# A change to a kernel

A Trainium2 kernel in raw Bass. Each change is traced through the code before it is run; then its result is given, and at the end why.

## The inputs

From the reference program:

~~~python
D_MODEL = 1024
BATCH = 1
SEQ = 1024
DEPTH = 1
DEC_BATCH = 8
DEC_SEQ = 1
PAST_LEN = 8192
PAGE_SIZE = 128
EPS = 1e-6
POOL_GROUPS = 4
POOL_IN = D_MODEL // 2
POOL_GC = POOL_IN // POOL_GROUPS
POOL_OUT_GC = D_MODEL // POOL_GROUPS
POOL_WINDOWS = (2, 4, 8, 16)
POOL_HIST = max(POOL_WINDOWS) - 1
RET_HEADS = 4
RET_DK = D_MODEL // 8
RET_DV = D_MODEL // RET_HEADS
RET_CHUNK = 128
ROPE_BASE = 10000.0
N_GROUPS = 4
EXPERTS_PER_GROUP = 8
N_EXPERTS = N_GROUPS * EXPERTS_PER_GROUP
TOP_K_EXPERT = 2
D_EXPERT = D_MODEL // 4
MOE_BLOCK = 128
QK_W = RET_HEADS * RET_DK
V_W = RET_HEADS * RET_DV
IN_SPLITS = (POOL_IN, POOL_IN + QK_W, POOL_IN + 2 * QK_W, POOL_IN + 2 * QK_W + V_W, POOL_IN + 2 * QK_W + V_W + D_MODEL)
IN_WIDTH = POOL_IN + 2 * QK_W + V_W + 2 * D_MODEL
kernel_name = 'hybrid_pool_retention_hmoe_step'
_drawn_inputs = setup_inputs
def setup_inputs(seed: int = 0) -> dict:
    key = jax.random.key(seed)
    ks = jax.random.split(key, 18)
    def nrm(k, shape, scale):
        return jax.random.normal(k, shape, jnp.float32) * scale
    return {
        'x_prompt': nrm(ks[0], (BATCH, SEQ, D_MODEL), 1.0),
        'x_sample': nrm(ks[1], (DEC_BATCH, DEC_SEQ, D_MODEL), 1.0),
        'state_pool': nrm(ks[2], (DEPTH, DEC_BATCH, POOL_HIST, POOL_IN), 1.0),
        'state_ret': nrm(ks[3], (DEPTH, DEC_BATCH, RET_HEADS, RET_DK, RET_DV), 0.5),
        'g_mix': 1.0 + nrm(ks[4], (DEPTH, D_MODEL), 0.05),
        'w_in': nrm(ks[5], (DEPTH, D_MODEL, IN_WIDTH), D_MODEL ** -0.5),
        'w_pool': nrm(ks[6], (DEPTH, POOL_GROUPS, POOL_GC, POOL_OUT_GC), POOL_GC ** -0.5),
        'pool_scale': 1.0 + nrm(ks[7], (DEPTH, D_MODEL), 0.1),
        'ret_gn': 1.0 + nrm(ks[8], (DEPTH, D_MODEL), 0.05),
        'w_out': nrm(ks[9], (DEPTH, D_MODEL, D_MODEL), D_MODEL ** -0.5),
        'g_ffn': 1.0 + nrm(ks[10], (DEPTH, D_MODEL), 0.05),
        'w_grp': nrm(ks[11], (DEPTH, D_MODEL, N_GROUPS), D_MODEL ** -0.5),
        'w_exp': nrm(ks[12], (DEPTH, D_MODEL, N_GROUPS, EXPERTS_PER_GROUP), D_MODEL ** -0.5),
        'w1': nrm(ks[13], (DEPTH, N_EXPERTS, D_MODEL, D_EXPERT), D_MODEL ** -0.5),
        'w3': nrm(ks[14], (DEPTH, N_EXPERTS, D_MODEL, D_EXPERT), D_MODEL ** -0.5),
        'w2': nrm(ks[15], (DEPTH, N_EXPERTS, D_EXPERT, D_MODEL), D_EXPERT ** -0.5),
        'g_final': 1.0 + nrm(ks[16], (D_MODEL,), 0.05),
    }
def setup_inputs(seed=0):
    import zlib
    import numpy as np
    out = dict(_drawn_inputs(seed))
    spreads = {}
    factors = {}
    for name, (base, spread) in spreads.items():
        noise = np.random.default_rng([zlib.crc32(name.encode()), seed]).standard_normal(out[name].shape)
        drawn = base * np.exp(spread * noise) if base else spread * noise
        out[name] = __import__('jax').numpy.asarray(drawn.astype(out[name].dtype))
    for name, factor in factors.items():
        out[name] = (out[name] * factor).astype(out[name].dtype)
    return out
~~~

## The kernel

This version passes the check below. Parts that the changes do not touch are left out, as marked.

~~~python
from contextlib import ExitStack
import numpy as np
import concourse.bass as bass
from concourse import mybir
F32 = mybir.dt.float32
F32R = mybir.dt.float32r
BF16 = mybir.dt.bfloat16
I32 = mybir.dt.int32
U32 = mybir.dt.uint32
ALU = mybir.AluOpType
ACT = mybir.ActivationFunctionType
AX = mybir.AxisListType.X
P = 128
D = 1024
KT = D // P
SEQ, NB, NTOK = 1024, 8, 1032
NT = 9
CH = SEQ // P
# ... lines 19 to 24 left out
LAST = NTOK - P
Q3 = 96
NE, EPG, FE = 32, 8, 256
SPILL = 16
HELD = 3
SR, SC = 8 * NB, D // 8
NBLK = NE + SPILL
SLOTS = 4
# ... lines 33 to 37 left out
def shape_constants():
    half = P // 2
    freqs = (10000.0 ** (-np.arange(half, dtype=np.float64) / half)).astype(np.float32)
    pos = np.concatenate([np.arange(SEQ), np.full(NB, PAST)]).astype(np.float32)
    ang = (pos[:, None] * freqs[None, :]).astype(np.float32).astype(np.float64)
    cs = np.zeros((P, 2, NTOK), np.float32)
# ... lines 44 to 64 left out
    m[:, IDENT:IDENT + P] = np.eye(P)
# ... lines 66 to 74 left out
    m[:, LIVE:LIVE + 2 * NT] = np.repeat(tok < NTOK, 2, axis=1)
    m[:, QMASK:QMASK + NB * 32] = (np.arange(32)[None, :] == 24 + np.arange(NB)[:, None]).reshape(1, -1)
    m[:, KMASK:KMASK + NB] = i[:, None] % 32 == 24 + np.arange(NB)[None, :]
    return cs, hc, m
IDENT, BEFORE, ONES, PLACE = 0, P, 2 * P, 3 * P
# ... lines 80 to 85 left out
KMASK = QMASK + NB * 32
IOTA = KMASK + NB
MISC = IOTA + SPILL + 4
class Region:
    def __init__(self, nc, start, size):
        self.nc, self.at, self.end, self.where = nc, start, start + size, {}
    def place(self, name, shape, dtype):
        t = self.nc.alloc_sbuf_tensor_at(name, list(shape), dtype, offset=self.at)
        self.where[name] = self.at
        self.at += -(-int(np.prod(shape[1:])) * 4 // 32) * 32
        assert self.at <= self.end, (name, self.at - self.end)
# ... lines 97 to 100 left out
    def do(self, ins):
        ins.then_inc(self.sem, 1)
        self.n += 1
        self.eng.wait_ge(self.sem, self.base + self.n)
        if self.carrier is not None:
            self.eng.sem_inc(self.carrier, 1)
# ... lines 107 to 118 left out
    steps.do(eng.scalar_tensor_tensor(out=t, in0=mean, scalar=EPS, in1=y, op0=ALU.add, op1=ALU.mult))
    steps.do(eng.scalar_tensor_tensor(out=t, in0=t, scalar=-0.5, in1=y, op0=ALU.mult, op1=ALU.mult))
# ... lines 121 to 124 left out
def step_kernel(nc, x_prompt, x_sample, state_pool, state_ret, g_mix, w_in, w_pool, pool_scale, ret_gn,
# ... lines 126 to 131 left out
    mixed_d = nc.dram_tensor("mixed_d", [NTOK, D], F32).ap()
    h2_d = nc.dram_tensor("h2_d", [NTOK, D], F32).ap()
    sum_d = nc.dram_tensor("sum_d", [NTOK, D], F32).ap()
    with ExitStack() as ctx:
        def sem(name):
            return ctx.enter_context(nc.semaphore(name))
        banks = [ctx.enter_context(nc.psum_tensor(f"bank{i}", [P, 512], F32)) for i in range(8)]
# ... lines 139 to 142 left out
        misc = whole.place("misc", [P, MISC], F32)
# ... lines 144 to 146 left out
        hT = [whole.place(n, [P, KT, NTOK], F32R) for n in ("hT_hi", "hT_lo")]
# ... lines 148 to 151 left out
        wvg_raw = nc.alloc_sbuf_tensor_at("wvg_raw", [P, 3, KT, DV], F32, offset=at_vg)
# ... lines 153 to 160 left out
        rb = Region(nc, at_small, whole.end - at_small)
        cs = rb.place("cs", [P, 2, NTOK], F32)
# ... lines 163 to 165 left out
        qT = rb.place("qT", [P, NTOK], F32)
        kT = rb.place("kT", [P, NTOK], F32)
# ... lines 168 to 171 left out
        wp_raw = nc.alloc_sbuf_tensor_at("wp_raw", [P, DV], F32, offset=rb.where["qx0"])
# ... lines 173 to 183 left out
        qm = rb.place("qm", [P, NB, 32], F32)
        ps32 = rb.place("ps32", [P, 32], F32)
        hist = nc.alloc_sbuf_tensor_at("hist", [P, P], F32, offset=rb.where["scm1"])
        kblk = nc.alloc_sbuf_tensor_at("kblk", [P, NB, P], F32R, offset=rb.where["line2"])
        kw = nc.alloc_sbuf_tensor_at("kw", [P, P], F32, offset=rb.where["line2"])
        ks = nc.alloc_sbuf_tensor_at("ks", [P, P], F32R, offset=rb.where["kz0"])
        vs = nc.alloc_sbuf_tensor_at("vs", [P, DV], F32R, offset=rb.where["v0"])
        rot = nc.alloc_sbuf_tensor_at("rot", [P, TC], F32, offset=rb.where["line2"])
        rh = Region(nc, at_hT, 2 * KT * NTOK * 4)
# ... lines 193 to 195 left out
        mi = [nc.alloc_sbuf_tensor_at("mixed_in0", [P, D], F32, offset=at_raw),
# ... lines 197 to 199 left out
        rc = Region(nc, at_small, whole.end - at_small)
        xr = [rc.place(f"x_again{i}", [P, D], F32) for i in range(2)]
        wo_raw = [nc.alloc_sbuf_tensor_at(f"wo_raw{k}", [P, D], F32, offset=at) for k, at in zip(range(3, KT), [
# ... lines 203 to 208 left out
        slot_hot = nc.alloc_sbuf_tensor_at("slot_hot", [P, NT, 2, P], BF16, offset=rc.at)
# ... lines 210 to 214 left out
        planes = nc.alloc_sbuf_tensor_at("planes", [P, NT, 2, 2, NE], BF16, offset=rc.at)
# ... lines 216 to 220 left out
        idx_tok = rc.place("idx_tok", [P, NBLK], I32)
# ... lines 222 to 227 left out
        w_bf = nc.alloc_sbuf_tensor_at("w_bf", [P, 2 * NT], BF16, offset=rc.at)
# ... lines 229 to 231 left out
        both_b = nc.alloc_sbuf_tensor_at("both_b", [P, NT, NE], BF16, offset=rc.at)
        rc.at += NT * NE * 2
        before_b = nc.alloc_sbuf_tensor_at("before_b", [P, NT + 1, NE], BF16, offset=rc.at)
        rc.at += (NT + 1) * NE * 2
        count_b = nc.alloc_sbuf_tensor_at("count_b", [P, 2, P], BF16, offset=rc.at)
        rc.at += 2 * P * 2
        assert rc.at <= whole.end
# ... lines 239 to 241 left out
        for i in range(SLOTS):
# ... lines 243 to 245 left out
            w13_lo.append(nc.alloc_sbuf_tensor_at(f"w13_lo{i}", [P, 2, KT, FE], F32R, offset=r.where[f"w13_{i}"]))
            w2_lo.append(nc.alloc_sbuf_tensor_at(f"w2_lo{i}", [P, 2, D], F32R, offset=r.where[f"w2_{i}"]))
# ... lines 248 to 253 left out
        ov_hot = nc.alloc_sbuf_tensor_at("ov_hot", [P, 2 * NT, P], BF16, offset=rs_.at)
        rs_.at += 2 * NT * P * 2
        ov_planes = nc.alloc_sbuf_tensor_at("ov_planes", [P, 2 * NT, 6 * SPILL], BF16, offset=rs_.at)
        rs_.at += 2 * NT * 6 * SPILL * 2
        assert rs_.at <= rs_.end
        rr = Region(nc, at_rest, at_hT + 2 * KT * NTOK * 4 - at_rest)
        w13_hi = rr.place("w13_hi", [P, KT, 2, FE], F32R)
        w2_hi = rr.place("w2_hi", [P, 4, 512], F32R)
        rx = Region(nc, at_small, whole.end - at_small)
        xg = [(rx if i < SLOTS - 1 else ry).place(f"xg{i}", [P, D], F32) for i in range(SLOTS)]
# ... lines 264 to 270 left out
        w_planes = nc.alloc_sbuf_tensor_at("w_planes", [P, 2 * NT, 3, NE], BF16, offset=rx.where["y1"])
# ... lines 272 to 275 left out
        held = rc.place("held", [P, 2 * NT], F32)
        held_rows = rc.place("held_rows", [P, NT], F32)
        row_pair = rc.place("row_pair", [P, NT], I32)
        row_held = rc.place("row_held", [P, NT], I32)
        assert rc.at <= whole.end
        fin = nc.alloc_sbuf_tensor_at("fin", [P, NT, D], F32, offset=at_W)
        assert at_W + NT * D * 4 <= rm.where["w2_1"]
        at_s = at_W + CH * D * 4
        fin_s = nc.alloc_sbuf_tensor_at("fin_s", [SR, SC], F32, offset=at_s)
# ... lines 285 to 290 stand in the diff
        LOGIT, TABLE, TOTAL = 0, 128, 320
        GROUP = 3 * P
        FIRST = [(j, tc) for tc in range(3) for j in range(3)]
        def group_cols(g):
            return slice(g * GROUP, min((g + 1) * GROUP, NTOK))
# ... lines 296 to 300 left out
        ident = misc[:, IDENT:IDENT + P]
# ... lines 302 to 304 left out
        def sample_cols(which):
            at = 88 + 32 * which
            return hs[:, at:at + HSTEP * KT].rearrange("p (k n) -> p k n", k=KT)[:, :, 0:NB]
# ... lines 308 to 310 left out
        rows_in = [sem(f"rows_in{t}") for t in range(NT)]
        raw_in = [sem(f"raw_in{i}") for i in range(3)]
        misc_in = sem("misc_in")
        gains_in = sem("gains_in")
# ... lines 315 to 329 left out
        y_out, z_out = sem("y_out"), sem("z_out")
        mix_out = [sem(f"mixed_out{i}") for i in range(2)]
        by_pe = {n: sem(n) for n in (
            "xt_mm", "g_col_mm", "uqk_mm", "g_mm", "v_mm", "kt_mm", "sc_mm", "o_mm", "kv_mm", "skv_mm", "so_mm",
            "ht_mm", "ut_mm", "ct_mm", "w_mm", "w_half_mm", "wo_used", "t2_mm", "l_mm", "count_mm", "list_mm",
# ... lines 335 to 340 left out
        by_dve = {n: sem(n) for n in (
# ... lines 342 to 345 left out
            "y_done", "z_done", "rows_known")}
# ... lines 347 to 350 left out
        S = {**by_pe, **by_act, **by_dve, **by_pool, **by_sp}
# ... lines 352 to 357 left out
        def after(n):
            return max(n, 0) + 1 if isinstance(n, int) else n + 1
        def carried(eng, who):
            eng.sem_inc(carrier[who], 1)
# ... lines 362 to 383 left out
        def first_tile(eng, t):
            eng.dma_start(xall[:, t, :], x_p[t * P:(t + 1) * P, :]).then_inc(rows_in[t], 16)
# ... lines 386 to 449 left out
        SUMS = [16 * len(range(i, NE - HELD, 2)) for i in range(2)]
# ... lines 451 to 457 left out
        def spilled(eng, step, build=None, end=None):
            eng.wait_ge(S["spill_known"], after(1))
            many = eng.value_load(spill[0:1, 2 * SPILL:2 * SPILL + 1], min_val=0, max_val=SPILL)
            with eng.If(many > 0):
                if build is not None:
                    build()
                eng.wait_ge(S["spill_built"], after(1))
                with eng.Fori(0, SPILL) as i:
                    live = eng.value_load(spill[0:1, bass.ds(i, 1)], min_val=0, max_val=1)
                    with eng.If(live > 0):
                        step(NE + i, i)
                    eng.nop()
                if end is not None:
                    end()
                eng.nop()
        def held_in(t):
            n = OVER.index(t)
# ... lines 475 to 483 stand in the diff
            return fin_s[:, :] if ORDER[n] == CH else fin[:, ORDER[n], :]
        def gain_of(n):
            return gfin_s[:, :] if ORDER[n] == CH else gfin_b[:, :]
        def rows_of(n):
            return slice(0, SR if ORDER[n] == CH else P)
        def halves_of(n):
            return (slice(0, 512), slice(512, D)) if n == NT - 1 else (slice(0, SC if ORDER[n] == CH else D),)
        def squares_before(b):
            return SQ3 + b + (b > 1)
        def in_parts(rows):
            return rows.rearrange("r (i c) -> (r i) c", c=SC)
# ... lines 495 to 498 left out
        def load_mixed(sp, t):
# ... lines 500 to 503 left out
            if t == CH:
                sp.dma_start(mi[s][0:NB, :], mixed_d[SEQ:NTOK, :]).then_inc(mi_in[s], 16)
            else:
                sp.dma_start(mi[s][:, :], mixed_d[t * P:(t + 1) * P, :]).then_inc(mi_in[s], 16)
        def load_x(sp, t):
# ... lines 509 to 513 left out
            if t == CH:
                sp.dma_start(xr[s][0:NB, :], x_s).then_inc(xr_in[s], 16)
# ... lines 516 to 534 left out
        def router_loads(sp):
            sp.wait_ge(S["skv_mm"], after(4 * H))
            sp.dma_start(gffn_b[:, :], g_ffn[0:1, :].to_broadcast([P, D])).then_inc(route_in, 16)
# ... lines 538 to 541 left out
        def stage_c_sp(sp):
# ... lines 543 to 546 left out
            def weights(b, s, g):
# ... lines 548 to 555 left out
                else:
                    sp.wait_ge(S["up_used"], after(KT * (b - SLOTS + 1)))
                    if not isinstance(b, int):
                        carried(sp, "sp")
# ... lines 560 to 562 left out
                if not is_first(b, SLOTS + 1):
                    sp.wait_ge(S["down_used"], after(4 * (b - SLOTS)))
                    if not isinstance(b, int):
                        carried(sp, "sp")
                down_weights(sp, expert_of((s - 1) % ROUND, g - (s == 0)), (s - 1) % SLOTS)
            sp.dma_start(gfin_b[:, :], g_final.unsqueeze(0).to_broadcast([P, D])).then_inc(gains_in, 16)
# ... lines 569 to 571 left out
            def more(b, i):
                sp.wait_ge(S["down_used"], after(4 * b))
                carried(sp, "sp")
                e = sp.value_load(spill[0:1, bass.ds(i + SPILL, 1)], min_val=0, max_val=NE - 1)
                up_weights(sp, e, 0)
                down_weights(sp, e, 0)
# ... lines 578 to 599 stand in the diff
                    sp.wait_ge(S["y_done"], after(n + 1 + half.start // 512))
                    sp.dma_start(dst[:, half], tile_of(n)[:, half]).then_inc(y_out, 16)
            sp.wait_ge(y_out, 16 * (NT + 1))
        def turned_mixed(t, b):
            return banks[5 if t == 0 and b == 1 else b][:, :]
# ... lines 605 to 611 left out
        def stage_c_act(act):
            def x2_first_half(t):
                act.wait_ge(S["t2_mm"], after(2 * t + 1))
                act.wait_ge(S["l_mm"], after(t - 1))
# ... lines 616 to 704 left out
            def held_read():
                act.wait_ge(S["z_done"], after(HELD))
                act.sem_inc(S["y_ev"], 4)
            def more(b, i):
# ... lines 709 to 719 left out
                y_out_of_psum(b, 0)
            spilled(act, more, held_read)
            act.activation(small[:, EPSC + 1:EPSC + 2], small[:, EPSC:EPSC + 1], ACT.Sqrt)
            for n in range(NT):
                r, t = rows_of(n), ORDER[n]
# ... lines 725 to 736 stand in the diff
                        act.wait_ge(S["sq_done"], after(squares_before(b)))
                        root_of_means(act, a, b).then_inc(S["root_done"], 1)
        def three(pe, out, lhs, rhs, first, last):
            pe.matmul(out, lhs[0], rhs[0], start=first, stop=False)
            pe.matmul(out, lhs[0], rhs[1], start=False, stop=False)
# ... lines 742 to 756 left out
        def stage_c_pe(pe, last_samples):
# ... lines 758 to 794 left out
            def router(t):
# ... lines 796 to 804 left out
                mm.then_inc(S["l_mm"], 1)
# ... lines 806 to 874 left out
            def idle_products(n, bank):
                for i in range(n):
                    pe.matmul(bank[:, 0:2 * P], ident, misc[:, 0:2 * P], start=True, stop=True)
            idle_products(6, banks[3])
            def spill_list():
# ... lines 880 to 884 left out
            def x_over(b, slot, used):
                pe.wait_ge(xg_in[slot], 16 * used)
                view = xg[slot][:, :].rearrange("p (d k) -> p k d", k=KT)
# ... lines 888 to 946 left out
            def more(b, i):
                x_over(b, 0, MAIN_USES[0] + i + 1)
                up(b, 0, 0)
                a_over(b, 0)
                down(b, 0, 0)
            def spill_start():
                pe.wait_ge(S["y_ev"], after(2 * NE))
# ... lines 954 to 959 stand in the diff
        def low_mixed(dve, t):
            s = t % 2
            for b in range(2):
                dve.wait_ge(S["m_hi"], after(2 * t + b + 1))
                at = (slice(None), slice(4 * b, 4 * b + 4), slice(None))
# ... lines 965 to 967 left out
        def low_samples(dve):
            for b in range(2):
# ... lines 970 to 972 left out
                dve.tensor_tensor(own[:, :, 32:32 + NB], turned_b[:, :, 0:NB], own[:, :, 0:NB], ALU.subtract)\
                    .then_inc(S["m_lo"], 1)
        def stage_c_dve(dve, front, finish_samples, finish_samples_rest):
            steps = front
            do = steps.do
            rev4 = misc[:, REV + 4:REV + 8]
            iota, place = misc[:, IOTA:IOTA + SPILL + 4], misc[:, PLACE:PLACE + P]
            goh, eq4, le = pick_s[:, 0:4], pick_s[:, 4:8], pick_s[:, 8:16]
            top8, hots, at8 = pick_s[:, 16:24], pick_s[:, 24:40], pick_s[:, 40:48].bitcast(U32)
            def along(v, n):
                return v.unsqueeze(2).to_broadcast([P, v.shape[1], n])
            def x2_second_half(t):
                dve.wait_ge(S["t2_mm"], after(2 * t + 2))
                dve.wait_ge(S["l_mm"], after(t - 1))
# ... lines 987 to 1012 left out
            def picks(t):
# ... lines 1014 to 1016 left out
                dve.wait_ge(S["l_mm"], after(t + 1))
                do(first_of(lg[:, 0:4], top, eq4, rev4, rank, goh))
                live = misc[:, LIVE + 2 * t:LIVE + 2 * t + 1]
# ... lines 1020 to 1025 left out
                do(dve.tensor_tensor(hots.rearrange("p (j e) -> p j e", j=2), along(at8[:, 0:2], 8),
                                     iota[:, 0:8].unsqueeze(1).to_broadcast([P, 2, 8]), ALU.is_equal))
                if t == CH:
                    do(dve.tensor_scalar(goh, goh, live, None, ALU.mult))
                do(dve.tensor_tensor(chosen[:, 2 * t:2 * t + 2, :].rearrange("p j (g e) -> p j g e", g=4),
                                     goh.unsqueeze(1).unsqueeze(3).to_broadcast([P, 2, 4, 8]),
                                     hots.rearrange("p (j e) -> p j e", j=2).unsqueeze(2).to_broadcast([P, 2, 4, 8]),
# ... lines 1033 to 1035 left out
                dve.tensor_tensor(planes[:, t, 0, :, :], chosen[:, 2 * t:2 * t + 2, :],
                                  along(misc[:, PAIR:PAIR + 2], NE), ALU.mult)
# ... lines 1038 to 1047 left out
            def places(t):
# ... lines 1049 to 1051 left out
                do(dve.tensor_tensor(tmp_pos[:, :, :], chosen[:, 2 * t:2 * t + 2, :],
                                     banks[7][:, at:at + NE].unsqueeze(1).to_broadcast([P, 2, NE]), ALU.mult))
# ... lines 1054 to 1065 left out
            def add_x_samples(n):
# ... lines 1067 to 1070 left out
                dve.tensor_tensor(x2[0:NB, CH, half], banks[4 + n][32:32 + NB, :], x2[0:NB, CH, half], ALU.add)\
# ... lines 1072 to 1075 left out
            for t in range(1, NT):
# ... lines 1077 to 1081 left out
                if t == 1:
# ... lines 1083 to 1086 left out
                    dve.tensor_copy(count_b[:, :, :].rearrange("p a n -> p (a n)"), misc[:, BEFORE:BEFORE + 2 * P])
# ... lines 1088 to 1108 left out
            do(dve.tensor_scalar(idx_tok[:, 0:NE], idx_pair[:, 0:NE], 1, None, ALU.logical_shift_right))
# ... lines 1110 to 1125 left out
            def weight_planes():
# ... lines 1127 to 1135 left out
                dve.tensor_tensor(w_planes[:, :, :, :], chosen[:, :, :].unsqueeze(2).to_broadcast([P, 2 * NT, 3, NE]),
                                  w_split[:, :, :].unsqueeze(3).to_broadcast([P, 2 * NT, 3, NE]), ALU.mult)\
# ... lines 1138 to 1185 left out
            st = Steps(dve, steps_spill)
            thr = misc[:, THR:THR + 8]
            def spill_known():
                dve.wait_ge(S["count_mm"], after(NT + 1))
                st.do(dve.tensor_reduce(most[:, :], banks[7][:, TOTAL:TOTAL + NE], AX, ALU.max))
# ... lines 1191 to 1198 left out
            def whole_rows():
                for b in range(NE - HELD, NE):
                    rows = xg[b % SLOTS]
                    dve.wait_ge(xg_in[b % SLOTS], 16 * (MAIN_USES[b % SLOTS] + 1))
                    if b == NE - HELD:
                        dve.wait_ge(S["y_ev"], after(2 * b + 2))
                        dve.tensor_tensor(rows[:, :], yb[b % 2][:, :], rows[:, :], ALU.add).then_inc(S["z_done"], 1)
# ... lines 1206 to 1212 left out
                    ins.then_inc(S["z_done"], 1)
            def rows_of_held():
                e = [expert_of(b % ROUND, ROUNDS) for b in range(NE - HELD, NE)]
                st.do(dve.tensor_tensor(held[:, :], chosen[:, :, e[0]], chosen[:, :, e[1]], ALU.add))
                for i in e[2:]:
                    st.do(dve.tensor_tensor(held[:, :], held[:, :], chosen[:, :, i], ALU.add))
                st.do(dve.scalar_tensor_tensor(out=held[:, :], in0=pos[:, :], scalar=float(P), in1=held[:, :],
                                               op0=ALU.is_lt, op1=ALU.mult))
                st.do(dve.tensor_tensor(held_rows[:, :], held[:, 0:2 * NT:2], held[:, 1:2 * NT:2], ALU.add))
# ... lines 1222 to 1229 stand in the diff
            rows_of_held()
            def same_rows():
# ... lines 1232 to 1237 stand in the diff
            def spill_list():
                st.do(dve.tensor_tensor(ov_wide[:, :, :], along(banks[7][:, TOTAL:TOTAL + NE], 8),
                                        thr.unsqueeze(1).to_broadcast([P, NE, 8]), ALU.is_gt))
                ov, ovend, ovstart = (ov_vec[:, i, 0:NE] for i in (1, 2, 3))
                q, rem, blk = (ov_vec[:, i, 0:2 * NT] for i in (4, 5, 6))
                st.do(dve.tensor_reduce(ov, ov_wide[:, :, :], AX, ALU.add))
                st.do(dve.tensor_tensor_scan(ovend, misc[:, ONES:ONES + NE], ov, 0.0, ALU.mult, ALU.add))
                st.do(dve.tensor_tensor(ovstart, ovend, ov, ALU.subtract))
                st.do(dve.tensor_tensor(ov_t8[:, :, :], along(pos[:, :], 8), thr.unsqueeze(1).to_broadcast([P, 2 * NT, 8]),
                                        ALU.is_ge))
                st.do(dve.tensor_reduce(q, ov_t8[:, :, :], AX, ALU.add))
                st.do(dve.scalar_tensor_tensor(out=rem, in0=q, scalar=-128.0, in1=pos[:, :], op0=ALU.mult, op1=ALU.add))
                st.do(dve.tensor_tensor(ov_hot[:, :, :], place.unsqueeze(1).to_broadcast([P, 2 * NT, P]), along(rem, P),
                                        ALU.is_equal))
                st.do(dve.tensor_tensor(ov_tmp[:, :, :], chosen[:, :, :], ovstart.unsqueeze(1).to_broadcast([P, 2 * NT, NE]),
                                        ALU.mult))
                st.do(dve.tensor_reduce(blk, ov_tmp[:, :, :], AX, ALU.add))
                st.do(dve.tensor_tensor(blk, blk, q, ALU.add))
                st.do(dve.tensor_scalar(q, q, 1.0, None, ALU.min))
                st.do(dve.tensor_tensor(blk, blk, q, ALU.mult))
                hot = ov_planes[:, :, 0:SPILL]
                st.do(dve.tensor_tensor(hot, iota[:, 1:SPILL + 1].unsqueeze(1).to_broadcast([P, 2 * NT, SPILL]),
                                        along(blk, SPILL), ALU.is_equal))
                st.do(dve.tensor_tensor(ov_planes[:, :, SPILL:2 * SPILL], hot, along(misc[:, PAIR:PAIR + 2 * NT], SPILL),
                                        ALU.mult))
                for i in range(3):
                    st.do(dve.tensor_tensor(ov_planes[:, :, (3 + i) * SPILL:(4 + i) * SPILL], hot,
                                            along(w_split[:, :, i], SPILL), ALU.mult))
                dve.tensor_tensor(ov_planes[:, :, 2 * SPILL:3 * SPILL], hot, along(misc[:, TILE:TILE + 2 * NT], SPILL),
                                  ALU.mult).then_inc(S["spill_hot"], 1)
                st.do(dve.tensor_tensor(ov_w[:, :, :], ovend.unsqueeze(1).to_broadcast([P, SPILL, NE]),
                                        along(iota[:, 0:SPILL], NE), ALU.is_le))
                st.do(dve.tensor_reduce(ov, ov_w[:, :, :], AX, ALU.add) if NE == SPILL else
                      dve.tensor_reduce(ov[:, 0:SPILL], ov_w[:, :, :], AX, ALU.add))
                st.do(dve.tensor_scalar(spill[:, SPILL:2 * SPILL], ov[:, 0:SPILL], NE - 1.0, None, ALU.min))
                st.do(dve.tensor_scalar(spill[:, 0:SPILL], iota[:, 0:SPILL], ovend[:, NE - 1:NE], None, ALU.is_lt))
                dve.wait_ge(S["spill_mm"], after(1))
                gap, pair = ov_vec[:, 0, 0:SPILL], ov_vec[:, 7, 0:SPILL]
                st.do(dve.tensor_reduce(slot_w[:, NE:NBLK], banks[0][:, 3 * SPILL:6 * SPILL]
                                        .rearrange("p (a e) -> p e a", a=3), AX, ALU.add))
                st.do(dve.tensor_scalar(gap, banks[0][:, 0:SPILL], -4096.0, 4096.0, ALU.mult, ALU.add))
                st.do(dve.tensor_scalar(pair, banks[0][:, 2 * SPILL:3 * SPILL], 2.0 * P, None, ALU.mult))
                st.do(dve.tensor_tensor(pair, pair, banks[0][:, SPILL:2 * SPILL], ALU.add))
                st.do(dve.tensor_tensor(idx_pair[:, NE:NBLK], gap, pair, ALU.add))
                st.do(dve.tensor_scalar(idx_tok[:, NE:NBLK], idx_pair[:, NE:NBLK], 1, None, ALU.logical_shift_right))
                dve.sem_inc(S["spill_built"], 1)
            def more(b, i):
                for q in range(UPS):
                    up_low(b, 0, q)
                x_low(b, 0)
                gate(b, 0)
# ... lines 1289 to 1295 stand in the diff
                    dve.scalar_tensor_tensor(out=tile[:, half], in0=tile[:, half], scalar=small[r, RS + n:RS + n + 1],
                                             in1=gain[:, half], op0=ALU.mult, op1=ALU.mult)\
                        .then_inc(S["y_done"], 1)
            dve.wait_ge(gains_in, GAINS)
            for kind, n in TAIL:
# ... lines 1301 to 1306 left out
        def stage_c_pool(pool):
            last_row = pool.alloc_register("last_row")
            pool.reg_mov(last_row, NTOK - 1)
            for t in range(NT):
                s = t % 2
                pool.wait_ge(S["h2_done"], after(t + 1))
                if t == 2:
                    pool.memset(no_row[:, :], 2 * NTOK).then_inc(S["icol_done"], 1)
                    pool.wait_ge(S["icol_done"], after(1))
                    carried(pool, "pool")
                    pool.indirect_dma_start(
                        out=junk_f[:, :], out_offset=None, in_=x_p,
                        in_offset=bass.IndirectOffsetOnAxis(ap=no_row[:, :], axis=0),
                        bounds_check=SEQ - 1, oob_is_err=False).then_inc(x2_out, 16)
                if t == CH:
                    pool.dma_start(h2_d[SEQ:NTOK, :], h2[s][0:NB, :]).then_inc(h2_out[s], 16)
                    pool.dma_start(sum_d[SEQ:NTOK, :], x2[0:NB, t, :]).then_inc(x2_out, 16)
                else:
                    pool.dma_start(h2_d[t * P:(t + 1) * P, :], h2[s][:, :]).then_inc(h2_out[s], 16)
                    pool.dma_start(sum_d[t * P:(t + 1) * P, :], x2[:, t, :]).then_inc(x2_out, 16)
# ... lines 1327 to 1330 left out
            def gather(b, slot, used, index):
                if not is_first(b, SLOTS):
                    pool.wait_ge(xg_in[slot], 16 * (used - 1))
                    carried(pool, "pool")
                    pool.wait_ge(S["xt2_mm"], after(2 * (b - SLOTS + 1)))
                    carried(pool, "pool")
                elif is_first(b, SLOTS) and slot == SLOTS - 1:
                    pool.wait_ge(x2_out, 16 * (NT + 1))
                if is_first(b, SLOTS):
                    index = idx_tok[:, b:b + 1]
                else:
                    pool.tensor_copy(index, idx_tok[:, bass.ds(b, 1)]).then_inc(S["icol_done"], 1)
                    pool.wait_ge(S["icol_done"], after(b - SLOTS + 2))
                    carried(pool, "pool")
                pool.indirect_dma_start(
                    out=xg[slot][:, :], out_offset=None, in_=h2_d,
                    in_offset=bass.IndirectOffsetOnAxis(ap=index, axis=0),
                    bounds_check=last_row, oob_is_err=False).then_inc(xg_in[slot], 16)
            def scatter(b, s, g, index):
# ... lines 1350 to 1352 left out
                elif not is_first(b, 2) and g is not None:
                    sums_before(pool, s, g)
                    carried(pool, "pool")
                pool.wait_ge(S["y_ev"], after(2 * b + 2))
                carried(pool, "pool")
                if is_first(b, SLOTS):
                    index = idx_tok[:, b:b + 1]
                pool.indirect_dma_start(
                    out=sum_d, out_offset=bass.IndirectOffsetOnAxis(ap=index, axis=0),
                    in_=yb[s2][:, :], in_offset=None,
                    bounds_check=last_row, oob_is_err=False, compute_op=ALU.add).then_inc(sum_out[s2], 16)
# ... lines 1364 to 1368 left out
            for b in range(NE - SLOTS, NE - HELD):
                scatter(b, b - ROUND * ROUNDS, ROUNDS, icol[b % ROUND][:, :])
            def indexed(rows):
                return bass.IndirectOffsetOnAxis(ap=rows, axis=0)
            for i in range(2):
                pool.wait_ge(sum_out[i], SUMS[i])
            for b in range(NE - HELD, NE):
                pool.wait_ge(xg_in[b % SLOTS], 16 * MAIN_USES[b % SLOTS])
                pool.wait_ge(S["xt2_mm"], after(2 * b + 2))
# ... lines 1378 to 1411 stand in the diff
        def _(sp):
            begin(sp, by_sp)
            first_tile(sp, 0)
            first_tile(sp, 2)
            first_load(sp, 0)
# ... lines 1417 to 1426 left out
            sp.dma_start(xall[0:P - NB, CH, :], x_p[LAST:SEQ, :]).then_inc(rows_in[CH], 16)
            sp.dma_start(xall[P - NB:P, CH, :], x_s).then_inc(rows_in[CH], 16)
            sp.dma_start(cs[:, :, :], c_cs).then_inc(turns_in, 16)
            sp.dma_start(hc[:, :, :], c_hc).then_inc(heads_in, 16)
            sp.dma_start(misc[:, P:MISC], c_misc[:, P:MISC]).then_inc(heads_in, 16)
# ... lines 1432 to 1435 left out
            sp.dma_start(gn_b[:, :], ret_gn[0:1, :].to_broadcast([P, D])).then_inc(gains_in, 16)
# ... lines 1437 to 1439 left out
            def store_states(h, g):
                sp.wait_ge(S["s_upd"], after(4 * h + g + 1))
                carried(sp, "sp")
                sp.dma_start(states(ret_s, h, g), sst[g % 2][:, :, :]).then_inc(ss_out[g % 2], 16)
            def load_states(h, g):
                if g >= 2:
                    sp.wait_ge(S["so_mm"], after(4 * h + g - 1))
                    carried(sp, "sp")
                    sp.wait_ge(ss_out[g % 2], 32 * h + 16)
                    carried(sp, "sp")
                sp.dma_start(sst[g % 2][:, :, :], states(state_ret, h, g)).then_inc(ss_in[g % 2], 16)
            def tail(h, between):
                between(0)
                sp.wait_ge(S["state_new"], after(8 * h + 8))
                carried(sp, "sp")
# ... lines 1455 to 1465 left out
                for s, v in ((ss_out[0], 32), (ss_out[1], 32), (st_out, 16), (u_out, 32)):
                    sp.wait_ge(s, v * h + v)
                    carried(sp, "sp")
                sp.sem_inc(S["head_stored"], 1)
            def pool_loads(h, first):
                if not first:
                    sp.wait_ge(S["o_mm"], after(8 * h))
                    carried(sp, "sp")
                    sp.wait_ge(S["wp_ready"], after(h))
                    carried(sp, "sp")
                sp.dma_start(hist[0:NB * HIST, :], state_pool[0].rearrange("b r c -> (b r) c")
# ... lines 1477 to 1479 left out
                sp.dma_start(ps_b[:, :], pool_scale[0:1, bass.ds(h * DV, DV)].to_broadcast([P, DV]))\
                    .then_inc(misc_in, 16)
            def head(h, first, last):
# ... lines 1483 to 1497 left out
                if not first:
                    sp.wait_ge(S["so_mm"], after(4 * h))
                    carried(sp, "sp")
# ... lines 1501 to 1503 left out
                carried(sp, "sp")
# ... lines 1505 to 1533 left out
        def _(act):
# ... lines 1535 to 1538 left out
            def square(t):
                act.wait_ge(rows_in[t], 32 if t == CH else 16)
# ... lines 1541 to 1564 left out
            def between_u(n):
# ... lines 1566 to 1574 left out
                elif n == 2:
# ... lines 1576 to 1580 left out
                    act.activation(sample_cols(0), hT[0][:, :, SEQ:NTOK], ACT.Copy)
                    for q in range(6, 10):
                        round_piece(act, q, 0, q)
            def head(h, first, last):
                act.wait_ge(S["v_mm"], after(9 * h))
                for n in range(3):
# ... lines 1587 to 1601 left out
                    else:
                        act.activation(line[0][:, HIST + 2 * TC:HIST + SEQ], bank[:, 0:TC - NB], ACT.Copy)
                        act.activation(line[0][:, HIST + SEQ + HIST:SPAN:16], bank[:, TC - NB:TC], ACT.Copy)\
# ... lines 1605 to 1608 left out
                tail = line[0][:, HIST + SEQ:SPAN].rearrange("p (b s) -> p b s", s=16)
                act.activation(tail[:, :, 0:HIST], banks[4][:, 0:NB * HIST].rearrange("p (b s) -> p b s", b=NB),
# ... lines 1611 to 1659 left out
        def _(pe):
# ... lines 1661 to 1666 left out
            def h_over(g, ks):
                for t in range(3 * g, 3 * g + 3) if g < 2 else (CH, 6, 7):
                    if ks[0] == 0:
                        pe.wait_ge(S["normed"], after((t if g < 2 else CH) + 1))
                    at = (t % 3) * P if t < CH else 2 * P - (P - NB)
# ... lines 1672 to 1709 left out
            def first_products():
                for i, (j, tc) in enumerate(FIRST):
# ... lines 1712 to 1733 left out
                    if i == 6:
                        pe.wait_ge(misc_in, 48)
                        pe.transpose(banks[4][:, 0:NB * HIST], hist[0:NB * HIST, :],
                                     ident[0:NB * HIST, 0:NB * HIST]).then_inc(S["ht_mm"], 1)
            def head(h, first):
                if first:
                    first_products()
                for n in range(9 if not first else 0):
# ... lines 1742 to 1756 left out
                    if n == 7:
                        pe.wait_ge(misc_in, 48 * h + 48)
                        pe.wait_ge(S["kz_ev"], after(9 * h))
                        pe.transpose(banks[4][:, 0:NB * HIST], hist[0:NB * HIST, :],
                                     ident[0:NB * HIST, 0:NB * HIST]).then_inc(S["ht_mm"], 1)
# ... lines 1762 to 1765 left out
                pe.transpose(banks[5][:, P:2 * P], line[0][:, HIST + SEQ:SPAN], ident).then_inc(S["ut_mm"], 1)
# ... lines 1767 to 1861 left out
        def _(dve):
# ... lines 1863 to 1968 left out
            def head(h, first, last):
# ... lines 1970 to 2025 left out
                def pool_means():
# ... lines 2027 to 2039 left out
                    dve.tensor_copy(ps32[:, 24:32], a[:, HIST + SEQ + HIST:SPAN:16]).then_inc(S["pool_ready"], 1)
# ... lines 2041 to 2106 left out
        def _(pool):
            pool.dma_start(misc[:, 0:P], c_misc[:, 0:P]).then_inc(const_in, 16)
            pool.dma_start(gmix[0:KT, :], g_mix[0].rearrange("(k p) -> k p", p=P)).then_inc(const_in, 16)
            begin(pool, by_pool)
            pool.wait_ge(gains_in, 16)
# ... lines 2112 to 2163 left out
~~~

## The check

Each version is built for the chip and then run in the instruction-level simulator with its race detector on. The run must end, and the outputs must be finite and agree with the reference within bounds. A version can fail by a data race, a semaphore race, a deadlock, NaN or inf, wrong values, a read of memory that it has not written, or a refusal by the build. The simulator fills memory that was never written with NaN and refuses most reads of bytes that still belong to an earlier tile.

## Change 1, to the kernel above

~~~diff
--- before.py
+++ after.py
@@ -285,6 +285,9 @@
         gfin_s = nc.alloc_sbuf_tensor_at("gfin_s", [SR, SC], F32, offset=at_s + 4 * SC)
         same_row = nc.alloc_sbuf_tensor_at("same_row", [SR, NB, 8], F32, offset=at_s + 8 * SC)
         row_of = nc.alloc_sbuf_tensor_at("row_of", [SR, NB], F32, offset=at_s + 12 * SC)
+        held_s = nc.alloc_sbuf_tensor_at("held_s", [SR, SC], F32, offset=at_s + 16 * SC)
+        spread = nc.alloc_sbuf_tensor_at("spread", [NB, NB, 8], F32, offset=at_s + 20 * SC)
+        keep = nc.alloc_sbuf_tensor_at("keep", [SR, 2], F32, offset=at_s + 24 * SC)
         SS, MS, RS = 0, 9, 18
         TX = 36
         STAT, MEAN, VAR, GUESS, HALF, TMP, NOW, GCOL, EPSC, GFCOL = 48, 54, 55, 56, 57, 58, 60, 72, 80, 84
@@ -475,9 +478,8 @@
             slot = SLOTS - HELD + n % HELD
             return xg_in[slot], 16 * (MAIN_USES[slot] + 2 + n // HELD)
         SQ2, SQ3, ROOT2, ROOT3 = NT + 1, 2 * NT + 1, 5, 5 + NT
-        AGAIN = (CH, 0, 1)
-        OVER = tuple(t for t in range(CH) if t not in AGAIN)
-        ORDER = (CH, 0, 2, 1, 3, 4, 5, 6, 7)
+        OVER = tuple(range(CH))
+        ORDER = (CH,) + OVER
         NORM_GROUPS = ((0, 2), (2, 4), (4, 6), (6, 9))
         GAINS = 16 * (2 + NB)
         def tile_of(n):
@@ -578,22 +580,23 @@
             def tiles_landed():
                 for t in OVER:
                     sp.wait_ge(rows_in[t], 32)
+                sp.wait_ge(rows_in[CH], 48)
             def tiles_again():
                 sp.wait_ge(S["parts_ready"], after(1))
                 sp.wait_ge(gains_in, GAINS)
                 for t in OVER:
                     sp.dma_start(fin[:, t, :], sum_d[t * P:(t + 1) * P, :]).then_inc(gains_in, 16)
+                sp.dma_start(fin_s[:, :], in_parts(sum_d[SEQ:NTOK, :])).then_inc(gains_in, 16)
             for i in range(2):
                 sp.wait_ge(sum_out[i], SUMS[i])
             for t in OVER:
                 sp.dma_start(fin[:, t, :], sum_d[t * P:(t + 1) * P, :]).then_inc(rows_in[t], 16)
+            sp.dma_start(fin_s[:, :], in_parts(sum_d[SEQ:NTOK, :])).then_inc(rows_in[CH], 16)
             for r in range(NB):
                 sp.dma_start(gfin_s[8 * r:8 * r + 8, :], g_final.rearrange("(i c) -> i c", c=SC)).then_inc(gains_in, 16)
             spilled(sp, more, tiles_landed, tiles_again)
             sp.wait_ge(z_out, 16 * HELD)
-            sp.dma_start(fin_s[:, :], in_parts(sum_d[SEQ:NTOK, :])).then_inc(rows_in[CH], 16)
-            for t in (0, 1):
-                sp.dma_start(fin[:, t, :], sum_d[t * P:(t + 1) * P, :]).then_inc(rows_in[t], 16)
+            sp.dma_start(held_s[:, :], in_parts(mixed_d[SEQ:NTOK, :])).then_inc(rows_in[CH], 16)
             for n, t in enumerate(ORDER):
                 dst = y_prompt[0, t * P:(t + 1) * P, :] if t < CH else in_parts(y_sample.rearrange("b o d -> (b o) d"))
                 for half in halves_of(n):
@@ -725,12 +728,12 @@
                 if t in OVER:
                     act.wait_ge(*held_in(t))
                 else:
-                    act.wait_ge(rows_in[t], 48 if t == CH else 32)
+                    act.wait_ge(S["z_done"], after(HELD + 1))
                 act.wait_ge(S["sq_done"], after(squares_before(n)))
                 act.activation(junk_f[r, 0:tile_of(n).shape[1]], tile_of(n), ACT.Square, scale=D ** -0.5,
                                accum_out=small[r, SS + n:SS + n + 1]).then_inc(S["sq_done"], 1)
                 if n == 1:
-                    act.wait_ge(S["l_mm"], after(NT + 1))
+                    act.wait_ge(S["l_mm"], after(NT + 2))
                     act.activation(small[0:SR, SS:SS + 1], banks[4][0:SR, 0:1], ACT.Copy).then_inc(S["sq_done"], 1)
                 for a, b in NORM_GROUPS:
                     if b == n + 1:
@@ -954,6 +957,8 @@
                 spill_list()
             spilled(pe, more, spill_start)
             pe.wait_ge(S["rows_known"], after(2))
+            pe.matmul(banks[4][0:SR, 1:2], spread[:, :, :].rearrange("p r i -> p (r i)"), held_rows[0:NB, CH:NT],
+                      start=True, stop=True).then_inc(S["l_mm"], 1)
             pe.wait_ge(S["sq_done"], after(SQ3 + 1))
             pe.matmul(banks[4][0:SR, 0:1], same_row[:, :, :].rearrange("p r i -> p (r i)"), small[0:SR, SS:SS + 1],
                       start=True, stop=True).then_inc(S["l_mm"], 1)
@@ -1222,8 +1227,8 @@
                 st.do(dve.scalar_tensor_tensor(
                     out=row_pair[:, :], in0=misc[:, TILE:TILE + 2 * NT:2], scalar=2.0 * P,
                     in1=misc[:, PAIR:PAIR + 1].to_broadcast([P, NT]), op0=ALU.mult, op1=ALU.add))
-                st.do(dve.tensor_scalar(held_rows[:, :], held_rows[:, :], -8192.0, 8192.0, ALU.mult, ALU.add))
-                st.do(dve.tensor_tensor(row_pair[:, :], held_rows[:, :], row_pair[:, :], ALU.add))
+                st.do(dve.tensor_scalar(held[:, 0:NT], held_rows[:, :], -8192.0, 8192.0, ALU.mult, ALU.add))
+                st.do(dve.tensor_tensor(row_pair[:, :], held[:, 0:NT], row_pair[:, :], ALU.add))
                 dve.tensor_scalar(row_held[:, :], row_pair[:, :], 1, None, ALU.logical_shift_right)\
                     .then_inc(S["rows_known"], 1)
             whole_rows()
@@ -1232,6 +1237,7 @@
                 dve.wait_ge(S["down_used"], after(4 * (NE - HELD + 1)))
                 st.do(dve.tensor_reduce(row_of[:, :], misc[0:SR, IDENT:IDENT + SR].rearrange("p (r i) -> p r i", i=8),
                                         AX, ALU.add))
+                dve.tensor_copy(spread[:, :, :], misc[0:NB, IDENT:IDENT + NB].unsqueeze(2).to_broadcast([NB, NB, 8]))
                 dve.tensor_copy(same_row[:, :, :], row_of[:, :].unsqueeze(2).to_broadcast([SR, NB, 8]))\
                     .then_inc(S["rows_known"], 1)
             same_rows()
@@ -1289,7 +1295,17 @@
                 a_low(b, 0)
                 for q in range(DOWNS):
                     down_low(b, 0, q)
-            spilled(dve, more, spill_list)
+            def sample_rows():
+                dve.wait_ge(S["l_mm"], after(NT + 1))
+                dve.tensor_copy(keep[:, 0:1], banks[4][0:SR, 1:2])
+                st.do(dve.tensor_scalar(keep[:, 1:2], banks[4][0:SR, 1:2], -1.0, 1.0, ALU.mult, ALU.add))
+                dve.wait_ge(rows_in[CH], 48)
+                st.do(dve.tensor_scalar(fin_s[:, :], fin_s[:, :], keep[:, 1:2], None, ALU.mult))
+                dve.wait_ge(rows_in[CH], 64)
+                dve.scalar_tensor_tensor(out=fin_s[:, :], in0=held_s[:, :], scalar=keep[:, 0:1], in1=fin_s[:, :],
+                                         op0=ALU.mult, op1=ALU.add).then_inc(S["z_done"], 1)
+            spilled(dve, more, spill_list, lambda: dve.wait_ge(gains_in, GAINS + 16 * NT))
+            sample_rows()
             def scale_rows(n):
                 r, tile, gain = rows_of(n), tile_of(n), gain_of(n)
                 for half in halves_of(n):
@@ -1378,34 +1394,49 @@
                 pool.indirect_dma_start(out=xg[b % SLOTS][:, :], out_offset=None, in_=sum_d,
                                         in_offset=indexed(idx_tok[:, b:b + 1]),
                                         bounds_check=last_row, oob_is_err=False).then_inc(xg_in[b % SLOTS], 16)
-            for t in OVER:
-                pool.wait_ge(rows_in[t], 32)
+            def rows_back(b, d):
+                pool.indirect_dma_start(out=d, out_offset=indexed(idx_tok[:, b:b + 1]),
+                                        in_=xg[b % SLOTS][:, :], in_offset=None,
+                                        bounds_check=last_row, oob_is_err=False).then_inc(z_out, 16)
             for i, b in enumerate(range(NE - HELD, NE)):
                 pool.wait_ge(S["z_done"], after(i + 1))
-                pool.indirect_dma_start(out=sum_d, out_offset=indexed(idx_tok[:, b:b + 1]),
-                                        in_=xg[b % SLOTS][:, :], in_offset=None,
-                                        bounds_check=last_row, oob_is_err=False).then_inc(z_out, 16)
+                rows_back(b, mixed_d)
             def more(b, i):
                 pool.wait_ge(S["xt2_mm"], after(2 * b))
                 carried(pool, "pool")
                 pool.wait_ge(sum_out[0], SUMS[0] + 16 * (b - NE))
                 carried(pool, "pool")
                 gather(b, 0, MAIN_USES[0] + i + 1, icol[0][:, :])
-                pool.wait_ge(z_out, 16 * HELD)
-                carried(pool, "pool")
                 scatter(b, 0, None, icol[0][:, :])
                 pool.wait_ge(sum_out[0], SUMS[0] + 16 * (b - NE + 1))
                 carried(pool, "pool")
+            def held_to_sums():
+                pool.wait_ge(z_out, 16 * HELD)
+                for t in OVER:
+                    pool.wait_ge(rows_in[t], 32)
+                pool.wait_ge(rows_in[CH], 48)
+                for b in range(NE - HELD, NE):
+                    rows_back(b, sum_d)
+                pool.wait_ge(z_out, 32 * HELD)
             def spill_sums():
+                for b in range(NE - HELD, NE):
+                    pool.indirect_dma_start(out=xg[b % SLOTS][:, :], out_offset=None, in_=sum_d,
+                                            in_offset=indexed(idx_tok[:, b:b + 1]), bounds_check=last_row,
+                                            oob_is_err=False).then_inc(z_out, 16)
+                pool.wait_ge(z_out, 48 * HELD)
+                for b in range(NE - HELD, NE):
+                    rows_back(b, mixed_d)
+                pool.wait_ge(z_out, 64 * HELD)
                 pool.sem_inc(S["parts_ready"], 1)
-                pool.wait_ge(gains_in, GAINS + 16 * len(OVER))
-            spilled(pool, more, end=spill_sums)
+                pool.wait_ge(gains_in, GAINS + 16 * NT)
+            spilled(pool, more, held_to_sums, spill_sums)
             pool.wait_ge(S["rows_known"], after(1))
             pool.wait_ge(z_out, 16 * HELD)
             for t in OVER:
                 landed, count = held_in(t)
                 pool.wait_ge(landed, count - 16)
-                pool.indirect_dma_start(out=fin[:, t, :], out_offset=None, in_=sum_d,
+                pool.wait_ge(rows_in[t], 32)
+                pool.indirect_dma_start(out=fin[:, t, :], out_offset=None, in_=mixed_d,
                                         in_offset=indexed(row_held[:, t:t + 1]),
                                         bounds_check=last_row, oob_is_err=False).then_inc(landed, 16)
         @block.sync
~~~

### Trace

1. Hunks in order.
 - Allocations: `held_s`, `spread` and `keep` at `at_s` + 16, 20 and 24·SC bytes.
 - Order: `OVER` becomes tiles 0..7 and `ORDER` is CH, 0..7.
 - SP: `fin_s` now loads early on `rows_in[CH]`, before the spill branch. `held_s` loads from `mixed_d` on the same semaphore after `z_out`. `tiles_again` adds a ninth DMA.
 - ACT: tile CH waits `z_done` HELD+1, and `l_mm` moves to NT+2.
 - PE: one more matmul, into bank 4 column 1.
 - DVE: `held_rows` stays 0/1, `spread` is built, and `sample_rows` is added.
 - Pool: held rows go to `mixed_d`. The spill branch copies them to `sum_d` and back, and the `rows_in` waits move.

2. Space. `at_s` = at_W + 32768 and SC = 128. `fin_s` takes bytes 0..512, `gfin_s` 512..1024, `same_row` 1024..1280, `row_of` 1536..1568, `held_s` 2048..2560, `spread` 2560..2816 and `keep` 3072..3080. The end is at_W + 35848, below at_W + 36864, which the assert places under `w2_1`. Nothing overlaps.

3. Do the new bytes still hold live weights? `spread` is written after `down_used` after(120), as `same_row` is. `held_s` is loaded after `z_out` 48, which needs all three `z_done` increments. `fin_s` is issued between tile 7 and `gfin_s`, whose bytes lie on either side of it. Tiles 0 and 1 now load after `sum_out` reaches SUMS, which includes the scatter of block 28. The wait that protects tile 7 may be in left-out lines; `fin_s` shares whatever it is.

4. Held flags. `held_rows` is no longer overwritten; `held[:, 0:NT]` takes 8192 − 8192·held, and `row_pair` reads that. Could a token count twice? Then the earlier formula would have given −8192 and lost its row. The body of `expert_of` is left out, so distinct groups for the held experts cannot be read directly. The index formula is unchanged.

5. New matmul. The stationary operand `spread` is [8, 64] fp32, the moving operand `held_rows[0:8, 8:9]` is [8, 1], and the output is `banks[4][0:64, 1:2]`. spread[k, r, i] is ident[k, r], so output row 8r+i is held[r], matching `in_parts`. Samples sit on partitions 0..7 of tile CH, as `x2[0:NB, CH]` shows. The writers finish before `rows_known` after(2): the increment sits on the `same_row` copy, behind `spread` on the same in-order engine.

6. Bank 4. DVE reads column 1 after `l_mm` after(NT+1), meaning nine router increments plus this one. The second matmul into column 0 waits `sq_done` SQ3+1. That is ACT's first tail square, which waits `z_done` after(4), issued by DVE after its PSUM reads. So PE and DVE do not overlap there. `start=True` of the second matmul clears bits, not data. ACT reads column 0 after `l_mm` after(11), the second matmul. Users of bank 4 in a spill block are left out.

7. Deadlock? PE issues the flag matmul first. DVE then needs `rows_in[CH]` 64, which needs SP's `held_s`, which needs `z_out` 48. That needs Pool's three scatters, which need `z_done` 1..3, issued by DVE earlier. ACT follows DVE, and PE's second matmul follows ACT. There is no cycle.

8. Pool's counts. `z_out` goes 48 for the held scatters, 96 after `held_to_sums`, 144 after the re-gathers and 192 after the second scatters. The waits 32·3, 48·3 and 64·3 match. `gains_in` grows by 9·16 in `tiles_again`; both waits say `GAINS + 16 * NT`.

9. `held_in` with eight tiles uses slots 1,2,3,1,2,3,1,2. Tile 0 waits MAIN_USES+2, tile 3 MAIN_USES+3 and tile 6 MAIN_USES+4. Pool waits `count - 16` before each gather, so no two gathers in flight share a semaphore. Each gather also waits `rows_in[t]` 32 before it overlays `fin`.

10. `mixed_d` contents. Rows SEQ..NTOK were written for `load_mixed`, so `held_s` is finite where keep = 0. Padding indices exceed `last_row` and are skipped. The old reads of `mixed_d` feed `h2_done`, long before `z_done`.

11. `rows_in[CH]` count by count. Two start-up loads (`x_p[LAST:SEQ]` and `x_s`) give 32. `fin_s` brings 16 and `held_s` another 16. DVE runs `dve.wait_ge(rows_in[CH], 48)`, scales `fin_s` by 1−keep, then waits for 64. The first wait is an intermediate value: is the second DMA held back until the first has landed?

12. Without a spill, SP issues `fin_s`, then eight `gfin_s` loads. `tiles_landed`, with its `sp.wait_ge(rows_in[CH], 48)`, is a build callback inside `eng.If(many > 0)` and is skipped. Then come `sp.wait_ge(z_out, 16 * HELD)` and the `held_s` DMA.
 - Could `z_out` imply it? Pool's loop with `rows_back(b, mixed_d)` on the main path waits only `z_done`; the removed loop waited tiles of `OVER` and now lives in `held_to_sums`, also conditional.
 - The printed `whole_rows` waits name `xg_in` and `y_ev`; a few of its lines are left out, but none printed names `rows_in[CH]`.
 - So nothing printed makes `held_s` follow the landing of `fin_s`.

13. Does the shared SP queue close it? The Trainium skill's DMA page says a DMA's engines finish independently, completion is not FIFO per issuing engine, and two in-flight DMAs on one semaphore let a wait pass before the first has fully landed. Here `fin_s` may contribute 12 and `held_s` 4, giving 48 with part of `fin_s` missing. DVE would then read and rewrite `fin_s` while the load still writes it. The final wait at 64 is sound; the one at 48 is not.

14. In the spill path SP waits for 48 inside `tiles_landed` before `held_s`, and DVE waits `GAINS + 16 * NT` for the second load, so the fault belongs to the ordinary path. With 2064 picks over 32 experts, about 64 each against 128 places, that path is the likely one.

15. Weighing. Space, operands, PSUM order, `z_out`, `l_mm` and the sample arithmetic hold where visible. The remaining fault is the wait for 48 on `rows_in[CH]`, which increments of two unordered DMAs can meet. The values would probably be right on a usual schedule, since `fin_s` is issued much earlier, but a race detector should object to the wait itself. The forecast is a semaphore race; the data race on `fin_s` is its consequence.

Verdict before the run: it fails with a semaphore race (chance of passing: 17 in 100).

### Result

The version deadlocked.

~~~text
DeadlockException: Deadlock detected!
simulate(): machine quiescent with 9 timeline(s) still parked — deadlock:
  Core 0: DVE waits for an instruction of its own.
  The program has branches, so an instruction said to be still to come may never run.
  Core 0: DVE is stuck at I-12760 (EventSemaphore, just before kernel.py:1303): steps_spill (Sem251) is 10 and must be >= 38. DVE I-12761 (TensorScalarPtr, kernel.py:1303) would add 1, but comes 1 instruction after this wait, on the same engine.
  Core 0: PL is stuck at I-13638 (EventSemaphore, just after kernel.py:1439): barrier_Pool_Activation_PE_DVE_SP_gather (Sem96) is 0 and must be >= 4. ACT I-13629 (Drain, just after kernel.py:300) would add 1, but comes 24 instructions after I-2987, where ACT is stuck; 3 more instructions would add to it.
  Core 0: SP is stuck at I-1129 (DMACopy, kernel.py:604): y_done (Sem241) is 1 and must be >= 2. DVE I-12775 (TensorScalarPtr, kernel.py:1312) would add 1, but comes 9 instructions after I-12760, where DVE is stuck; 9 more instructions would add to it.
  Core 0: ACT is stuck at I-2987 (EventSemaphore, just before kernel.py:733): z_done (Sem242) is 4 and must be >= 5. DVE I-12764 (TensorScalarPtr, kernel.py:1305) would add 1, but comes 3 instructions after I-12760, where DVE is stuck.
  Core 0: PE is stuck at I-9276 (Matmult, kernel.py:963): sq_done (Sem184) is 20 and must be >= 21. ACT I-2988 (Activation, kernel.py:733) would add 1, but comes 1 instruction after I-2987, where ACT is stuck; 9 more instructions would add to it.
~~~

## Trying a fix

DVE waits for 38 on `steps_spill`, which holds 10. `Steps.do` raises `self.n` when the code is built, even inside `eng.If(many > 0)`. Nine steps precede the branch, `spill_list` adds 28 that this run skipped, and the first step of `sample_rows` is the tenth executed but the 38th counted. The change's `st.do` calls after `spilled` set it off; SP, ACT and PE wait behind DVE. A repair can use a count equal on both paths: `z_done` is raised only outside the branch in printed lines, so both steps use it and ACT's target grows by two. Lowering `n` would make the wait vacuous after a spill. The wait for 48 on `rows_in[CH]` (step 13), not yet reached, is mended on SP.

~~~diff
--- before.py
+++ after.py
@@ -597,4 +597,5 @@
             spilled(sp, more, tiles_landed, tiles_again)
             sp.wait_ge(z_out, 16 * HELD)
+            sp.wait_ge(rows_in[CH], 48)
             sp.dma_start(held_s[:, :], in_parts(mixed_d[SEQ:NTOK, :])).then_inc(rows_in[CH], 16)
             for n, t in enumerate(ORDER):
@@ -729,5 +730,5 @@
                     act.wait_ge(*held_in(t))
                 else:
-                    act.wait_ge(S["z_done"], after(HELD + 1))
+                    act.wait_ge(S["z_done"], after(HELD + 3))
                 act.wait_ge(S["sq_done"], after(squares_before(n)))
                 act.activation(junk_f[r, 0:tile_of(n).shape[1]], tile_of(n), ACT.Square, scale=D ** -0.5,
@@ -1299,7 +1300,10 @@
                 dve.wait_ge(S["l_mm"], after(NT + 1))
                 dve.tensor_copy(keep[:, 0:1], banks[4][0:SR, 1:2])
-                st.do(dve.tensor_scalar(keep[:, 1:2], banks[4][0:SR, 1:2], -1.0, 1.0, ALU.mult, ALU.add))
+                dve.tensor_scalar(keep[:, 1:2], banks[4][0:SR, 1:2], -1.0, 1.0, ALU.mult, ALU.add)\
+                    .then_inc(S["z_done"], 1)
+                dve.wait_ge(S["z_done"], after(HELD + 1))
                 dve.wait_ge(rows_in[CH], 48)
-                st.do(dve.tensor_scalar(fin_s[:, :], fin_s[:, :], keep[:, 1:2], None, ALU.mult))
+                dve.tensor_scalar(fin_s[:, :], fin_s[:, :], keep[:, 1:2], None, ALU.mult).then_inc(S["z_done"], 1)
+                dve.wait_ge(S["z_done"], after(HELD + 2))
                 dve.wait_ge(rows_in[CH], 64)
                 dve.scalar_tensor_tensor(out=fin_s[:, :], in0=held_s[:, :], scalar=keep[:, 0:1], in1=fin_s[:, :],
~~~

From 4, `z_done` climbs to 5, 6 and 7 on either path, matching two DVE waits and ACT's `after(HELD + 3)`. Pool's waits stop at 4, before the new increments. On SP, `held_s` now follows all of `fin_s`, so its 16 cannot stand in for missing ones at 48. No space or semaphore is added. The remaining risk is the tail that has not run yet, including left-out lines; it weighs less than the two closed faults. Chance of passing: 82 in 100.

The patched version passed the check.

The pass confirms that the run ends with right values once both step counts no longer depend on the skipped branch; the patched version was not run on a chip. The patch cures the fault. The patch was never run without SP's wait for 48, so no run shows that this wait is needed. It gives up overlap of the `held_s` load with the landing of `fin_s`; a semaphore of its own for `held_s` would keep that.

## Why change 1 failed

A wait value fixed while the program is built must be reached by the increments of whichever path runs, and must not be reached before the step that it guards has finished. The rule comes from the body of `Steps.do` and from `with eng.If(many > 0):`, and the run confirms its first half. In the original kernel no printed `st.do` follows the branch, which protected these lines. A chip that skips the branch would wait for ever as well (not run).

The trace in hindsight. Step 7 went wrong. It followed only waits between engines and closed with "There is no cycle." It passed over the waits hidden in `st.do(dve.tensor_scalar(keep[:, 1:2], ...`, although the `do` body, `spilled` and the calls in `spill_list` are printed. Step 14 even judged the path without a spill likely, which is the one where the count fails, and step 8 recounted `z_out` and `gains_in` but not `steps_spill`.

Steps 11 to 13 describe a separate hazard: 48 on `rows_in[CH]` can be met by parts of two DMAs in flight. The Trainium skill's DMA page supports it; the failing run stopped before DVE reached that wait and did not report it, and the patched version does not have it. Step 15 ranked it first although the deadlock is certain whenever no block spills. Its sentence "The remaining fault is the wait for 48" is false, because the wait on `steps_spill` is a fault as well. Its guess that the values "would probably be right on a usual schedule" could not be tested, because without a spill the run never ends.

To carry over. When steps on one counter stand both inside a runtime branch and after it, compare each wait value fixed at build time with the increments made on each path, the skipped branch included.
